# A change to a kernel

A Trainium2 kernel in Tile for eight cores. Each change is traced through the code before it is run; then its result is given, and at the end why.

## The inputs

From the reference program:

~~~python
D_MODEL = 1024
BATCH = 1
SEQ = 256
DEPTH = 4
GRID_W = 64
CTX_LEN = 256
N_MIXERS = 3
N_HEADS = 16
HEAD_DIM = D_MODEL // N_HEADS
WIN_H = 8
WIN_W = 16
CONV_W = 3
POOL_WINDOWS = (2, 4, 8, 16)
N_POOL_GROUPS = len(POOL_WINDOWS)
POOL_GC = D_MODEL // N_POOL_GROUPS
D_FF = ((8 * D_MODEL // 3 + 255) // 256) * 256
N_MOD = 6
EPS = 1e-6
N_LAYERS_A = (DEPTH + 2) // 3
N_LAYERS_B = (DEPTH + 1) // 3
N_LAYERS_C = DEPTH // 3
kernel_name = "hybrid_natten_shortconv_pool_dit"
_drawn_inputs = setup_float32
def setup_float32(seed: int = 0) -> dict:
    key = jax.random.key(0)
    ks = jax.random.split(key, 20)
    D, F = D_MODEL, D_FF
    f32 = jnp.float32
    def nrm(k, shape, s):
        return jax.random.normal(k, shape, f32) * s
    return {
        "x": nrm(ks[0], (BATCH, SEQ, D), 1.0),
        "c": nrm(ks[1], (BATCH, D), 1.0),
        "ctx": nrm(ks[2], (BATCH, CTX_LEN, D), 1.0),
        "c_ctx": nrm(ks[3], (D,), 1.0),
        "adaln_w": nrm(ks[4], (DEPTH, D, N_MOD * D), 0.5 * D ** -0.5),
        "adaln_b": nrm(ks[5], (DEPTH, N_MOD * D), 0.02),
        "norm_mix_g": 1.0 + nrm(ks[6], (DEPTH, D), 0.05),
        "norm_ffn_g": 1.0 + nrm(ks[7], (DEPTH, D), 0.05),
        "ffn_w1": nrm(ks[8], (DEPTH, D, F), D ** -0.5),
        "ffn_w3": nrm(ks[9], (DEPTH, D, F), D ** -0.5),
        "ffn_w2": nrm(ks[10], (DEPTH, F, D), F ** -0.5),
        "na_w_qkv": nrm(ks[11], (N_LAYERS_A, D, 3 * D), D ** -0.5),
        "na_w_o": nrm(ks[12], (N_LAYERS_A, D, D), D ** -0.5),
        "na_rpb": nrm(ks[13], (N_LAYERS_A, N_HEADS, 2 * WIN_H - 1, 2 * WIN_W - 1), 0.2),
        "sc_w_in": nrm(ks[14], (N_LAYERS_B, D, 3 * D), D ** -0.5),
        "sc_conv_w": nrm(ks[15], (N_LAYERS_B, CONV_W, D), CONV_W ** -0.5),
        "sc_w_out": nrm(ks[16], (N_LAYERS_B, D, D), D ** -0.5),
        "pool_w": nrm(ks[17], (N_LAYERS_C, N_POOL_GROUPS, POOL_GC, POOL_GC), POOL_GC ** -0.5),
        "pool_scale": 1.0 + nrm(ks[18], (N_LAYERS_C, D), 0.1),
        "final_g": 1.0 + nrm(ks[19], (D,), 0.05),
    }
def setup_float32(seed=0):
    import zlib
    import numpy as np
    out = dict(_drawn_inputs(seed))
    spreads = {}
    factors = {'na_rpb': 8.0}
    for name, (base, spread) in spreads.items():
        noise = np.random.default_rng([zlib.crc32(name.encode()), seed]).standard_normal(out[name].shape)
        drawn = base * np.exp(spread * noise) if base else spread * noise
        out[name] = __import__('jax').numpy.asarray(drawn.astype(out[name].dtype))
    for name, factor in factors.items():
        out[name] = (out[name] * factor).astype(out[name].dtype)
    return out
def setup_inputs():
    return {k: jnp.asarray(v).astype(jnp.bfloat16) for k, v in setup_float32(0).items()}
~~~

## The kernel

This version passes the check below. Parts that the changes do not touch are left out, as marked.

~~~python
from concourse import mybir
import concourse.bass as bass
BF = mybir.dt.bfloat16
F32 = mybir.dt.float32
AL = mybir.AluOpType
AF = mybir.ActivationFunctionType
AX = mybir.AxisListType
GROUP = [list(range(8))]
S8 = ("core_a", "core_b", "hbm")
EPS = 1e-6
RS2 = (16 / 5) ** 2
T = 256
WINDOW = 5
NB = {"x": 2, "c": 2, "x0": 1, "x1": 1}
def home(s, t):
    return (s, t) if len(s) == 1 else ("x", int(s[1]))
def si_of(s):
    return 0 if s[0] == "x" else 1
def shifts(t):
    return 2 if t == 0 else 0
# ... lines 21 to 40 left out
def chain(a, b):
    yield from a
    return (yield from b)
def both(*gens):
    out, live = [None] * len(gens), list(enumerate(gens))
    while live:
        for i, g in list(live):
            try:
                next(g)
            except StopIteration as e:
                out[i] = e.value
                live.remove((i, g))
                continue
            yield
    return out
class K:
    def __init__(self, tc, ins, outs, pools):
        self.tc, self.nc, self.ins, self.outs = tc, tc.nc, ins, outs
        self.cst, self.wt, self.ex, self.ac, self.ps = pools
        self.n = 0
        self.cc, self.sems, self.wq, self.open = {}, {}, [], None
    def psum(self, shape, tag, dtype=F32):
        self.n += 1
        return self.ps.tile(shape, dtype, name=f"{tag}_{self.n}", tag=tag, bufs={"mm": 4, "big": 2, "msc": 2}[tag])
    def act(self, shape, tag, dtype=F32, bufs=None):
        self.n += 1
        kw = {} if bufs is None else {"bufs": bufs}
        return self.ac.tile(shape, dtype, name=f"{tag}_{self.n}", tag=tag, **kw)
    def raw(self, t):
        return t[:].bitcast(mybir.dt.int32)
    def chan(self, stream, outs, ring=None):
        self.shut(True)
        outs = list(outs)
        block = self.tc.collective(replica_groups=GROUP, shared_outs=[t[:] for t in outs], sems=ring or len(outs), stream=stream)
        cc = block.__enter__()
        self.open = stream, block, cc, outs
        self.cc[stream] = cc
        self.sems[stream] = list(cc.sems)[-len(outs):]
    def shut(self, wait):
        if self.open:
            _, block, cc, outs = self.open
            if wait:
                cc.wait_entry_barrier(synchronizes=[t[:] for t in outs])
            block.__exit__(None, None, None)
            self.open = None
    def exch(self, out, src, pattern, kind, stream):
        self.send(self.cc[stream], out, src, pattern, kind, stream)
        if self.open and self.open[0] == stream:
            self.shut(False)
    def send(self, cc, out, src, pattern, kind, stream):
        r = self.sems[stream].pop(0)
        inc = cc.remote_dma_broadcast_einops(self.raw(out), self.raw(src), remote_sem=r, **{kind: pattern})
        cc.wait_inc(r, inc, acquire=[out[:]])
    def gbuf(self, kind, s, t):
        self.n += 1
        w = 128 if kind in ("Go", "Z") else 130 + shifts(t)
        hs, ht = home(s, t)
        tag = "G2" if kind == "Gf" else kind
        return self.ex.tile([128, 8, w], BF, name=f"{kind}{s}_{self.n}", tag=f"{tag}{ht}_{hs}", bufs=2 if tag in ("Gm", "G2") else 1)
    def wdma(self, out, in_):
# ... lines 101 to 104 left out
        self.wq.append(i)
    def setup(self):
        nc, ins, cst = self.nc, self.ins, self.cst
# ... lines 108 to 110 left out
        self.adw = {}
        cT = cst.tile([128, 2], BF, name="cT")
        self.xl = {s: cst.tile([128, 2, 128], BF, name=f"xl_{s}") for s in "cx"}
# ... lines 114 to 123 left out
        self.W["qkv0"] = self.load_cols("wqkv0", ins["na_w_qkv"][0], 4, (1,))
# ... lines 125 to 131 left out
        self.W["qkv0"].update(self.load_cols("wqkv0", ins["na_w_qkv"][0], 4, (0, 2)))
# ... lines 133 to 139 left out
        idb = cst.tile([128, 128], BF, name="idb")
        nc.vector.tensor_copy(idb[:], idf[:])
# ... lines 142 to 145 left out
        self.idf, self.idb, self.ones = idf, idb, ones
        th = cst.tile([128, 2], F32, name="cth")
        nc.scalar.activation(th[:], cT[:], AF.Tanh, scale=0.5)
        hc = cst.tile([128, 2], F32, name="chalf")
        nc.vector.tensor_scalar(hc[:], cT[:], 0.5, None, AL.mult)
        sc = cst.tile([128, 2], BF, name="silu_c")
        nc.vector.scalar_tensor_tensor(sc[:], th[:], 1.0, hc[:], AL.add, AL.mult)
# ... lines 153 to 157 left out
    def residual_in(self, s):
        nc = self.nc
        pt = self.psum([128, 2, 128], "msc", BF)
        for t in range(2):
            nc.tensor.transpose(pt[:, t, :], self.xl[s][:, t, :], self.idb[:])
        yield
        for t in range(2):
            xt = self.act([128, 128], f"xT{t}_{s}", bufs=3)
            nc.vector.tensor_copy(xt[:], pt[:, t, :])
            self.xT[s, t] = xt[:]
            yield
    def vectors(self, V, n):
        nc, cst = self.nc, self.cst
        vps = self.psum([128, n], "msc", BF)
        nc.tensor.transpose(vps[:], V[:, :], self.idb[0:n, 0:n])
# ... lines 173 to 176 left out
    def vec2(self):
# ... lines 178 to 180 left out
        for i in range(3):
            self.nc.vector.tensor_scalar(self.taps[:, i, :], self.idb[:], self.VT2[:, 5 + i:6 + i], None, AL.mult)
        yield
    def load_adaln(self, l, a, b):
        d = self.adw.setdefault(l, {})
        for j in range(a, b):
            d[j] = self.wt.tile([128, 1024], BF, name=f"adw{l}_{j}", tag="adw", bufs=8)
# ... lines 188 to 190 left out
    def adaln(self, l, j0, j1):
        nc, n, adw = self.nc, (j1 - j0) * 2, self.adw[l]
        ps = self.psum([128, 8, n], "msc")
        for c in range(8):
            for j in range(j0, j1):
                nc.tensor.matmul(ps[:, c, (j - j0) * 2:(j - j0) * 2 + 2], lhsT=adw[j][:, c * 128:(c + 1) * 128],
                                 rhs=self.sc[:], start=True, stop=True)
        yield
        snd = self.ex.tile([128, 8, n], F32, name=f"mods{l}_{j0}")
        nc.vector.tensor_copy(snd[:], ps[:])
        rcv = self.modr[(l, j0)]
        self.exch(rcv, snd, "R p S f -> S p R f", "rearrange", "m")
# ... lines 203 to 206 left out
    def adaln_recv(self, l, j0, j1):
        nc, rcv, M = self.nc, self.modr[(l, j0)], self.M[l]
        nc.vector.tensor_reduce(M[:, j0:j1, :].rearrange("p j s -> p (j s)"), rcv[:].rearrange("p r n -> p n r"), axis=AX.X, op=AL.add)
        yield
        for s in range(2):
            nc.vector.tensor_tensor(M[:, j0:j1, s], M[:, j0:j1, s], self.VT[:, 4 + l * 6 + j0:4 + l * 6 + j1], AL.add)
        yield
        A = self.A[l]
        for jj in (1, 4):
            if j0 <= jj < j1:
                g = self.VT if jj == 1 else self.VT2
                nc.vector.tensor_scalar(A[:, jj, :], M[:, jj, :], 1.0, g[:, l:l + 1], AL.add, AL.mult)
        if j0 <= 5 < j1:
            nc.vector.tensor_scalar(A[:, 5, :], M[:, 5, :], 0.5, None, AL.mult)
        if l == 2 and j0 <= 2 < j1:
            nc.vector.tensor_scalar(A[:, 2, :], M[:, 2, :], self.VT2[:, 8:9], None, AL.mult)
# ... lines 223 to 247 left out
    def load_ffn(self, l):
        nc = self.nc
        w1 = self.wt.tile([128, 8, 352], BF, name=f"w1_{l}", tag="w1", bufs=2)
        w3 = self.wt.tile([128, 8, 352], BF, name=f"w3_{l}", tag="w3", bufs=2)
        w2 = self.wt.tile([128, 3, 1024], BF, name=f"w2_{l}", tag="w2", bufs=2)
        for h in range(4):
            for w, nm in ((w1, "ffn_w1"), (w3, "ffn_w3")):
                self.wdma(w[:, 2 * h:2 * h + 2, :], self.ins[nm][l, 256 * h:256 * h + 256].rearrange("(k p) c -> p k c", p=128))
        for k in range(3):
            m = 128 if k < 2 else 96
            for h in range(2):
                self.wdma(w2[0:m, k, 512 * h:512 * h + 512], self.ins["ffn_w2"][l, 128 * k:128 * k + m, 512 * h:512 * h + 512])
        return w1, w3, w2
    def bias_consts(self):
# ... lines 262 to 264 left out
        for half, dr0 in ((0, 5), (1, 4)):
            src = bass.AP(tensor=h[:, :, :, :].tensor, offset=dr0 * 31 - 48, ap=[[1, 64], [465, 4], [1, 219]])
            self.wdma(raw[half * 64:(half + 1) * 64], src)
        self.mask = mask = self.cst.tile([128, 64], BF, name="wmask")
        nc.gpsimd.memset(mask[:], 0.0)
        for half in range(2):
            m = mask[half * 64:(half + 1) * 64]
# ... lines 272 to 277 left out
        for half in range(2):
            fs = flip[:, half * 64:(half + 1) * 64]
            nc.gpsimd.affine_select(out=fs, in_=fs, compare_op=AL.not_equal, fill=1.0, base=-63 - 64 * half,
# ... lines 281 to 283 left out
    def biases(self):
        for lh in range(4):
            r = self.raw_b[:, lh, :]
            win = bass.AP(tensor=r.tensor, offset=r.offset, ap=[list(r.ap[0]), [31, 6], [1, 64]])
            self.nc.vector.tensor_tensor(self.B[:, lh], win, self.mask[:].unsqueeze(1).to_broadcast([128, 6, 64]), AL.add)
            yield
            if lh == 1:
                yield from self.pool_matrix()
    def pool_consts(self):
        nc, cst = self.nc, self.cst
        self.df = cst.tile([128, 2, T], F32, name="pm_d")
        nc.gpsimd.iota(self.df[:], pattern=[[-128, 2], [1, T]], base=0, channel_multiplier=-1, allow_small_or_imprecise_dtypes=True)
        self.ed = cst.tile([128, 2, 8], F32, name="pm_e")
        for i, (b, st) in enumerate(((0, 1), (8, -1))):
            nc.gpsimd.iota(self.ed[:, i, :], pattern=[[st, 8]], base=b, channel_multiplier=0, allow_small_or_imprecise_dtypes=True)
    def pool_scalars(self):
        nc, cst = self.nc, self.cst
        vp = nc.vector.partition_id()
        self.grp = vp // 2
        tab = cst.tile([128, 4, 4], F32, name="pm_tab")
        for w in range(4):
            h = float(1 << w)
            for i, v in enumerate((h, 1 - h, 2 * h, 0.5 / h)):
                nc.gpsimd.memset(tab[:, w, i:i + 1], v)
        self.tab = tab
    def pool_matrix(self):
        nc, cst = self.nc, self.cst
        self.pm_h = h = cst.tile([128, 4], F32, name="pm_h")
        nc.vector.tensor_copy(h[:].unsqueeze(1), self.tab[:, bass.ds(self.grp, 1), :])
        self.PM = cst.tile([128, 2, T], BF, name="PM")
        cnt = cst.tile([128, 2, 8], F32, name="pm_c")
        self.pm_i = inv = cst.tile([128, T], F32, name="pm_i")
        nc.vector.tensor_scalar(cnt[:], self.ed[:], h[:, 0:1], h[:, 2:3], AL.add, AL.min)
        nc.vector.tensor_copy(inv[:, 8:T - 8], h[:, 3:4].to_broadcast([128, T - 16]))
        nc.vector.reciprocal(inv[:, 0:8], cnt[:, 0, :])
        nc.vector.reciprocal(inv[:, T - 8:T], cnt[:, 1, :])
        yield
        for t in range(2):
            yield from self.pool_rows(t)
    def pool_rows(self, t):
        nc, h, inv = self.nc, self.pm_h, self.pm_i
        a = self.act([128, T], "pm_a", bufs=1)
        b = self.act([128, T], "pm_b", bufs=1)
        nc.vector.scalar_tensor_tensor(a[:], self.df[:, t, :], h[:, 0:1], inv[:], AL.is_le, AL.mult)
        yield
        nc.vector.scalar_tensor_tensor(b[:], self.df[:, t, :], h[:, 1:2], a[:], AL.is_ge, AL.mult)
        yield
        d, e = t * 128, (1 - t) * 128
# ... lines 332 to 346 stand in the diff
        nc.scalar.activation(sq[:], xT, AF.Square)
        yield
        if scale is not None:
            nc.vector.tensor_scalar(P[:, 0:128], xT, scale, None, AL.mult)
            yield
        return sq
    def norm_send(self, kind, s, t, P, sq):
        nc = self.nc
        pss = self.psum([128, 1], "msc")
        nc.tensor.matmul(pss[:], lhsT=sq[:], rhs=self.ones[:], start=True, stop=True)
        yield
        c = 128 + shifts(t)
        nc.vector.tensor_scalar(P[:, c:c + 2].bitcast(F32), pss[:], RS2 / 1024, RS2 * EPS / 8, AL.mult, AL.add)
        G = self.dst[s, kind].pop(0)
        self.exch(G, P, "R p f -> S p R f", "repeat", s)
        yield
        return G
    def rs_col(self, G):
        nc, I32 = self.nc, mybir.dt.int32
        nt = len(G)
        m = self.act([128, nt], "rs_m", bufs=4)
        for t, g in enumerate(G):
            c = 128 + shifts(t)
            nc.vector.tensor_reduce(m[:, t:t + 1], g[:, :, c:c + 2].bitcast(F32).rearrange("p r t -> p t r"), axis=AX.X, op=AL.add)
            yield
        yi = self.act([128, nt], "rs_y", I32, bufs=4)
        nc.vector.tensor_scalar(yi[:], m[:].bitcast(I32), -0.5, float(0x5F3759DF), AL.mult, AL.add)
        yield
        y = yi[:].bitcast(F32)
        q = self.act([128, nt], "rs_q", bufs=4)
        nc.vector.tensor_tensor(q[:], y, y, AL.mult)
        yield
        v = self.act([128, nt], "rs_v", bufs=4)
        nc.vector.scalar_tensor_tensor(v[:], q[:], -1.0, m[:], AL.mult, AL.mult)
        yield
        p = self.act([128, nt], "rs_p", bufs=4)
        nc.vector.scalar_tensor_tensor(p[:], v[:], 4.2, v[:], AL.add, AL.mult)
        yield
        p2 = self.act([128, nt], "rs_p2", bufs=4)
        nc.vector.scalar_tensor_tensor(p2[:], p[:], 7.0, v[:], AL.add, AL.mult)
        yield
        rs = self.act([128, nt], "rs", bufs=6)
        nc.vector.scalar_tensor_tensor(rs[:], p2[:], 7.0, y, AL.add, AL.mult)
        yield
        return rs
    def rs_row(self, rs):
        nc, nt = self.nc, rs.shape[1]
        rp = self.psum([128, nt, 128], "msc")
        for t in range(nt):
            nc.tensor.matmul(rp[:, t, :], lhsT=rs[:, t:t + 1].to_broadcast([128, 128]), rhs=self.idf[:], start=True, stop=True)
        yield
        R = self.act([128, nt, 128], "R", bufs=4)
        nc.scalar.copy(R[:], rp[:])
        yield
        return R
    def proj(self, G, w_of, M=128):
        nc = self.nc
        ps = self.psum([128, len(G), 130], "mm")
        for t, g in enumerate(G):
            n = 128 + shifts(t)
            for k in range(8):
                nc.tensor.matmul(ps[0:M, t, 0:n], lhsT=w_of(k), rhs=g[:, k, 0:n], start=(k == 0), stop=(k == 7))
            yield
        return ps
    def tok(self, ps, M=128):
        return ps[0:M, :, 0:128]
    def shift(self, ps, s, M=128, scale=None):
        c = 128 + si_of(s)
        b = self.act([128, 1], "b", bufs=12)
        if scale is None:
            self.nc.scalar.copy(b[0:M, :], ps[0:M, 0, c:c + 1])
        else:
            self.nc.scalar.activation(b[0:M, :], ps[0:M, 0, c:c + 1], AF.Copy, scale=scale)
        return b
    def qk(self, ps, R, s, nm):
        nc = self.nc
        f = 0.125 if nm == "q" else 1.0
        t = self.act([128, 2, 128], "qk_t", bufs=3)
        nc.vector.tensor_tensor(t[:], self.tok(ps), R[:], AL.mult)
        yield
        b = self.shift(ps, s, scale=f)
        o = self.act([128, T], f"{nm}_{s}", BF, bufs=1)
        nc.scalar.activation(o[:], t[:].rearrange("p a b -> p (a b)"), AF.Identity, bias=b[:], scale=f)
        yield
        return o
# ... lines 432 to 437 stand in the diff
        R = yield from self.rs_row(rs)
        for nm in ps:
            d[nm] = yield from self.qk(ps[nm], R, s, nm)
        pv = self.psum([128, 3, 128], "mm")
        for t in (2, 0, 1):
            for k in range(8):
                lhs = G[t][:, k, 0:128] if t < 2 else G[0][:, k, c:c + 1].to_broadcast([128, 128])
                nc.tensor.matmul(pv[:, t, :], lhsT=lhs, rhs=w[2][:, k, :], start=(k == 0), stop=(k == 7))
            yield
        vb = self.act([128, 128], "vb", bufs=2)
        nc.scalar.copy(vb[:], pv[:, 2, :])
        yield
        d["v"] = v = self.act([128, 2, 128], f"v_{s}", BF, bufs=1)
# ... lines 451 to 460 stand in the diff
                hs = slice(h * 64, (h + 1) * 64)
                key = (h, t) if nb == 2 else h
                if key not in tiles:
                    tiles[key] = self.psum([128, 2, T], "mm")
                S = tiles[key]
                for j, kv in enumerate(kvs):
                    b = lbias is not None and j == 0
                    slot = S[:, j if nb == 2 else t, :]
                    nc.tensor.matmul(slot, lhsT=q[hs, t * 128:(t + 1) * 128], rhs=kv["k"][hs, :], start=True, stop=not b)
                    if b:
                        d0 = 2 - 2 * t
# ... lines 472 to 480 stand in the diff
        nc.vector.tensor_reduce(nm[:], S, axis=AX.X, op=AL.max, negate=True)
        yield
        P = self.act([128, W], "P", BF, bufs=4)
        sm = self.act([128, 1], "psumr", bufs=4)
        nc.scalar.activation(P[:], S, AF.Exp, bias=nm[:], accum_out=sm[:])
        yield
        r = self.act([128, 1], "rcp", bufs=4)
        nc.vector.reciprocal(r[:], sm[:])
        yield
        Pn = self.act([128, W], "Pn", BF, bufs=4)
# ... lines 491 to 530 stand in the diff
    def residual(self, ps, gate, s, t):
        hs, ht = home(s, t)
        xn = self.act([128, 128], f"xT{ht}_{hs}", bufs=3)
        self.nc.vector.scalar_tensor_tensor(xn[:], ps, gate, self.xT[s, t], AL.mult, AL.add)
        self.xT[s, t] = xn[:]
    def ffn(self, l, s, G):
        nc, nb = self.nc, NB[s]
        w1, w3, w2 = self.W[f"f{l}"]
        rows = (128, 128, 96)
        own = s if nb == 2 else "xc"[int(s[1])]
        a = [self.act([128, nb, 128], f"a{i}_{own}", BF, bufs=1) for i in range(3)]
        wide = [128, nb, 128]
        def gate_a(i, p1, p3):
            m = rows[i]
            t1 = self.act(wide, f"t1_{own}", bufs=2)
            nc.vector.tensor_tensor(t1[0:m], self.tok(p1, m), R[0:m], AL.mult)
            yield
            t3 = self.act(wide, f"t3_{own}", bufs=2)
            nc.vector.tensor_tensor(t3[0:m], self.tok(p3, m), R[0:m], AL.mult)
            yield
            b1, hb = self.shift(p1, s, m), self.shift(p1, s, m, 0.5)
            h1 = self.act(wide, f"h1_{own}", BF, bufs=2)
            nc.scalar.activation(h1[0:m], t1[0:m], AF.Identity, bias=b1[0:m])
            yield
            th = self.act(wide, f"th_{own}", bufs=2)
            nc.scalar.activation(th[0:m], t1[0:m], AF.Tanh, bias=hb[0:m], scale=0.5)
            yield
            b3 = self.shift(p3, s, m)
            h3 = self.act(wide, f"h3_{own}", BF, bufs=2)
            nc.scalar.activation(h3[0:m], t3[0:m], AF.Identity, bias=b3[0:m])
            yield
            return h1, h3, th
        def gate_b(i, h1, h3, th):
            m = rows[i]
            g = self.act(wide, f"g_{own}", BF, bufs=2)
            nc.vector.tensor_tensor(g[0:m], h1[0:m], h3[0:m], AL.mult)
            yield
            nc.vector.scalar_tensor_tensor(a[i][0:m], th[0:m], 1.0, g[0:m], AL.add, AL.mult)
            yield
        def half(i, j):
# ... lines 571 to 576 stand in the diff
        R = R[:]
        ga = yield from gate_a(0, p, q)
        p = yield from half(1, 0)
        q = yield from half(1, 1)
        gb = yield from gate_a(1, p, q)
        yield from gate_b(0, *ga)
        p = yield from half(2, 0)
# ... lines 584 to 627 stand in the diff
        wide = [128, 2, 128]
        tcv = self.act(wide, f"t1_{s}", bufs=2)
        nc.vector.tensor_tensor(tcv[:], self.tok(pc), R[:], AL.mult)
        yield
        tv = self.act(wide, f"t3_{s}", bufs=2)
        nc.vector.tensor_tensor(tv[:], self.tok(pv), R[:], AL.mult)
        yield
        bc, bv = self.shift(pc, s), self.shift(pv, s)
        gc = self.act(wide, f"h1_{s}", BF, bufs=2)
        nc.scalar.activation(gc[:], tcv[:], AF.Identity, bias=bc[:])
        yield
        cv = self.act([128, T + 2], "cv", BF, bufs=2)
        nc.vector.memset(cv[:, 0:1], 0.0)
        nc.vector.memset(cv[:, T + 1:T + 2], 0.0)
        flat = "p a b -> p (a b)"
        nc.vector.scalar_tensor_tensor(cv[:, 1:T + 1], tv[:].rearrange(flat), bv[:], gc[:].rearrange(flat), AL.add, AL.mult)
        yield
        pb = yield from self.proj(G, lambda k: win[0][:, k, :])
        tb = self.act(wide, f"th_{s}", bufs=2)
        nc.vector.tensor_tensor(tb[:], self.tok(pb), R[:], AL.mult)
        yield
# ... lines 649 to 663 stand in the diff
        for t in range(2):
            us.append(self.act([128, 2, 128], f"usel{t}", BF, bufs=2))
            nc.vector.tensor_copy(us[t][:], G[t][:, bass.ds(self.grp * 2, 2), 0:128])
            yield
        rs = yield from self.rs_col(G)
        pz = self.psum([128, 2, 128], "msc")
        for t in range(2):
            for k in range(2):
                nc.tensor.matmul(pz[:, t, :], lhsT=us[t][:, k, :], rhs=self.W["pw"][:, k, :], start=(k == 0), stop=(k == 1))
            yield
        z = []
        for t in range(2):
# ... lines 676 to 686 stand in the diff
        P = self.ex.tile([128, 132], BF, name=f"Pf{s}", tag=f"P{ht}_{hs}", bufs=2)
        nc.vector.memset(P[:, 128:130], 0.0)
        yield
        yield from self.ffn_sum(3, s, t)
        sq = yield from self.norm_a(s, t, P, None)
        u = self.act([128, 128], "uf", BF, bufs=2)
        nc.vector.tensor_scalar(u[:], self.xT[s, t], self.VT2[:, 4:5], None, AL.mult)
        yield
        pt = self.psum([128, 128], "big", BF)
        nc.tensor.transpose(pt[:], u[:], self.idb[:])
        yield
        nc.vector.tensor_copy(P[:, 0:128], pt[:])
        yield
        G = yield from self.norm_send("Gf0", s, t, P, sq)
        rs = yield from self.rs_col([G])
        O = self.ex.tile([128, 8, 128], BF, name=f"O{t}{s}", tag=f"Y{ht}_c", bufs=1)
        nc.vector.tensor_scalar(O[:, 0:6], G[:, 0:6, 0:128], rs[:], None, AL.mult)
        yield
        nc.scalar.activation(O[:, 6:8], G[:, 6:8, 0:128], AF.Copy, scale=rs[:])
        nc.sync.dma_start(out=self.outs[0][0, ht * 128:(ht + 1) * 128, :], in_=O[:].rearrange("p r f -> p (r f)"))
        yield
    def phase(self, i, s):
        kinds = (("Gm",), ("Go", "G2", "Z", "Gm"), ("Go", "G2", "Z", "Gm", "G2"), ("Z", "Gm"), ("Go",), ("G2", "Z", "Gf"))[i]
        outs = []
        for k in kinds:
            for t in range(NB[s]):
                G = self.gbuf(k, s, t)
                self.dst.setdefault((s, f"{k}{t}"), []).append(G)
# ... lines 715 to 777 stand in the diff
        yield
        self.load1f()
        yield
        self.load2()
        yield
        self.load3()
        yield
    def warm(self, n):
        ps = self.psum([128, 512], "msc")
        for _ in range(n):
# ... lines 788 to 794 stand in the diff
            for _ in range(n):
                next(self.gen[name])
    def load1(self):
        self.load_adaln(1, 0, 6)
        self.W["win"] = self.load_cols("win", self.ins["sc_w_in"][0], 4, (1, 2, 0))
        self.W["o1"] = self.load_o("wout", self.ins["sc_w_out"][0])
    def load1f(self):
        self.W["f1"] = self.load_ffn(1)
    def load2(self):
        self.load_adaln(2, 0, 6)
        self.W["pw"] = self.cst.tile([128, 2, 128], BF, name="pw")
        self.wdma(self.W["pw"][:], self.ins["pool_w"][0, 0].rearrange("(k p) c -> p k c", p=128))
        self.W["f2"] = self.load_ffn(2)
    def load3(self):
        self.load_adaln(3, 0, 6)
        self.W["qkv3"] = self.load_cols("wqkv1", self.ins["na_w_qkv"][1], 4, (1, 2, 0))
        self.W["o3"] = self.load_o("wo1", self.ins["na_w_o"][1])
# ... lines 812 to 818 stand in the diff
                     for k, n in (((0, 0), 2), ((0, 2), 4), ((1, 0), 6), ((2, 0), 6), ((3, 0), 6))}
        self.chan("m", self.modr.values(), ring=72)
        self.setup()
        self.load_adaln(0, 2, 6)
# ... lines 823 to 841 stand in the diff
def kernel(tc, ins, outs):
    with tc.sbuf_pool(name="cst", bufs=1) as cst, tc.sbuf_pool(name="wt", bufs=1) as wt, \
            tc.sbuf_pool(name="ex", bufs=1) as ex, tc.sbuf_pool(name="ac", bufs=2) as ac, \
            tc.psum_pool(name="ps", bufs=1) as ps:
        E = mybir.EngineType
        with tc.manual_schedule(engines={E.PE, E.Activation, E.DVE, E.Pool}):
            K(tc, ins, outs, (cst, wt, ex, ac, ps)).run()
~~~

## The check

Each version is built for the chip and then run in the instruction-level simulator with its race detector on. The run must end, and the outputs must be finite and agree with the reference within bounds. A version can fail by a data race, a semaphore race, a deadlock, NaN or inf, wrong values, a read of memory that it has not written, or a refusal by the build. The simulator fills memory that was never written with NaN and refuses most reads of bytes that still belong to an earlier tile. Tile gives a tile its slot at its first write; tiles of one tag take their slots in the order in which the code first writes them, while other ready work may be reordered; a deadlock over slots is found when the kernel is built.

## Change 1, to the kernel above

~~~diff
--- before.py
+++ after.py
@@ -332,15 +332,13 @@
         nc.vector.tensor_tensor(self.PM[:, t, d:d + 128], b[:, d:d + 128], self.idf[:], AL.subtract)
         nc.vector.tensor_copy(self.PM[:, t, e:e + 128], b[:, e:e + 128])
         yield
-    def norm_prep(self, l, half, s):
-        out = []
-        for t in range(NB[s]):
-            hs, ht = home(s, t)
-            P = self.ex.tile([128, 130 + shifts(t)], BF, name=f"P{l}{half}{s}{t}", tag=f"P{ht}_{hs}", bufs=2)
-            if shifts(t):
-                self.nc.vector.tensor_copy(P[:, 128:130], self.M[l][:, 3 * half, :])
-            out.append(P)
-        return out
+    def norm_prep(self, l, half, s, t):
+        hs, ht = home(s, t)
+        P = self.ex.tile([128, 130 + shifts(t)], BF, name=f"P{l}{half}{s}{t}", tag=f"P{ht}_{hs}", bufs=2)
+        if shifts(t):
+            self.nc.vector.tensor_copy(P[:, 128:130], self.M[l][:, 3 * half, :])
+        yield
+        return P
     def norm_a(self, s, t, P, scale):
         nc, xT = self.nc, self.xT[s, t]
         sq = self.act([128, 128], "xsq", BF, bufs=4)
@@ -432,6 +430,8 @@
     def qkv(self, l, s, G, d):
         nc, c, w = self.nc, 128 + si_of(s), self.W[f"qkv{l}"]
         ps = {"k": (yield from self.proj(G, lambda k: w[1][:, k, :]))}
+        if "q" in d:
+            yield from self.phase(4 if l else 1, s)
         rs = yield from self.rs_col(G)
         if "q" in d:
             ps["q"] = yield from self.proj(G, lambda k: w[0][:, k, :])
@@ -451,10 +451,9 @@
         for t in range(2):
             nc.vector.scalar_tensor_tensor(v[:, t, :], pv[:, t, :], rs[:, t:t + 1], vb[:], AL.mult, AL.add)
             yield
-    def scores(self, q, kvs, lbias):
+    def scores(self, q, kvs, lbias, out):
         nc = self.nc
         nb = len(kvs)
-        out = {}
         tiles = {}
         for t in range(2):
             for h in range(2):
@@ -472,9 +471,9 @@
                         nc.tensor.matmul(slot, lhsT=self.flip[:], rhs=self.B[:, lbias * 2 + h, d0:d0 + 4, :].rearrange("p a b -> p (a b)"), start=False, stop=True)
                 out[h, t] = S[:] if nb == 2 else S[:, t, :]
                 yield
-        return out
     def softmax(self, S, W):
         nc = self.nc
+        S = S()
         if W == 512:
             S = S.rearrange("p a b -> p (a b)")
         nm = self.act([128, 1], "nmax", bufs=4)
@@ -491,40 +490,38 @@
         nc.vector.tensor_scalar(Pn[:], P[:], r[:], None, AL.mult)
         yield
         return Pn
-    def attend(self, s, l, kvs, lbias):
+    def attend(self, s, l, kvs, t):
         nc = self.nc
         nk = 2 * len(kvs)
-        S = yield from self.scores(kvs[0]["q"], kvs, lbias)
-        self.Go[s] = []
-        for t in range(2):
-            Pn = yield from both(*(self.softmax(S[h, t], nk * 128) for h in range(2)))
-            PT = []
-            for h in range(2):
-                tp = self.psum([128, nk, 128], "big", BF)
-                for k in range(nk):
-                    nc.tensor.transpose(tp[:, k, :], Pn[h][:, k * 128:(k + 1) * 128], self.idb[:])
-                yield
-                PT.append(self.act([128, nk, 128], f"PT{h}", BF, bufs=2))
-                (nc.scalar.copy if t == 0 or h == 0 else nc.vector.tensor_copy)(PT[h][:], tp[:])
-                yield
-            po = self.psum([128, 128], "msc")
-            for h in range(2):
-                hs = slice(h * 64, (h + 1) * 64)
-                for k in range(nk):
-                    nc.tensor.matmul(po[hs, :], lhsT=kvs[k // 2]["v"][:, k % 2, hs], rhs=PT[h][:, k, :], start=(k == 0), stop=(k == nk - 1))
-            yield
-            o = self.ex.tile([128, 128], BF, name=f"o{l}_{s}{t}", tag=f"o{t}_{s}", bufs=2)
-            nc.vector.tensor_copy(o[:], po[:])
-            self.o_send(o, s, t)
-            yield
+        S = self.S[s, l]
+        Pn = yield from both(*(self.softmax(lambda h=h: S[h, t], nk * 128) for h in range(2)))
+        PT = []
+        for h in range(2):
+            tp = self.psum([128, nk, 128], "big", BF)
+            for k in range(nk):
+                nc.tensor.transpose(tp[:, k, :], Pn[h][:, k * 128:(k + 1) * 128], self.idb[:])
+            yield
+            PT.append(self.act([128, nk, 128], f"PT{h}", BF, bufs=2))
+            (nc.scalar.copy if h == 0 or nk == 4 and t == 0 else nc.vector.tensor_copy)(PT[h][:], tp[:])
+            yield
+        po = self.psum([128, 128], "msc")
+        for h in range(2):
+            hs = slice(h * 64, (h + 1) * 64)
+            for k in range(nk):
+                nc.tensor.matmul(po[hs, :], lhsT=kvs[k // 2]["v"][:, k % 2, hs], rhs=PT[h][:, k, :], start=(k == 0), stop=(k == nk - 1))
+        yield
+        o = self.ex.tile([128, 128], BF, name=f"o{l}_{s}{t}", tag=f"o{t}_{s}", bufs=2)
+        nc.vector.tensor_copy(o[:], po[:])
+        self.o_send(o, s, t)
+        yield
     def o_send(self, o, s, t):
         G = self.dst[s, f"Go{t}"].pop(0)
-        self.Go[s].append(G)
+        self.Go[s, t] = G
         self.exch(G, o, "R p f -> S p R f", "repeat", s)
     def out_proj(self, w, gate, s, t):
         ps = self.psum([128, 128], "msc")
         for k in range(8):
-            self.nc.tensor.matmul(ps[:], lhsT=w[:, k, :], rhs=self.Go[s][t][:, k, :], start=(k == 0), stop=(k == 7))
+            self.nc.tensor.matmul(ps[:], lhsT=w[:, k, :], rhs=self.Go[s, t][:, k, :], start=(k == 0), stop=(k == 7))
         yield
         self.residual(ps[:], gate, s, t)
         yield
@@ -571,6 +568,8 @@
             m, w = rows[i], (w1, w3)[j]
             return self.proj(G, lambda k: w[:, k, i * 128:i * 128 + m], m)
         p = yield from half(0, 0)
+        if l == 2:
+            yield from self.phase(3, s)
         rs = yield from self.rs_col(G)
         q = yield from half(0, 1)
         R = yield from self.rs_row(rs)
@@ -584,44 +583,46 @@
         q = yield from half(2, 1)
         yield from gate_b(1, *gb)
         ga = yield from gate_a(2, p, q)
-        banks = [[self.psum([128, 4, 128], tag) for tag in ("big", "mm")] for _ in range(nb)]
-        def down(t, b, kts):
-            for o in range(4):
-                mt = b * 4 + o
-                for kt in kts:
-                    m = rows[kt]
-                    nc.tensor.matmul(banks[t][b][:, o, :], lhsT=w2[0:m, kt, mt * 128:(mt + 1) * 128], rhs=a[kt][0:m, t, :],
-                                     start=(kt == 0 and o == 0), stop=(kt == 2 and o == 3))
+        self.down[s] = [[self.psum([128, 4, 128], tag) for tag in ("big", "mm")] for _ in range(nb)], a, w2
         for t in range(nb):
             for b in range(2):
-                down(t, b, (0, 1))
+                self.down_part(s, t, b, (0, 1))
                 yield
         yield from gate_b(2, *ga)
-        self.Z[s] = []
-        for t in range(nb):
-            hs, ht = home(s, t)
-            Y = self.ex.tile([128, 8, 128], BF, name=f"Y{l}{s}{t}", tag=f"Y{ht}_{hs}", bufs=1)
-            for b in range(2):
-                down(t, b, (2,))
+    def down_part(self, s, t, b, kts):
+        banks, a, w2 = self.down[s]
+        for o in range(4):
+            mt = b * 4 + o
+            for kt in kts:
+                m = (128, 128, 96)[kt]
+                self.nc.tensor.matmul(banks[t][b][:, o, :], lhsT=w2[0:m, kt, mt * 128:(mt + 1) * 128], rhs=a[kt][0:m, t, :],
+                                      start=(kt == 0 and o == 0), stop=(kt == 2 and o == 3))
+    def ffn_send(self, l, s, t):
+        nc = self.nc
+        hs, ht = home(s, t)
+        Y = self.ex.tile([128, 8, 128], BF, name=f"Y{l}{s}{t}", tag=f"Y{ht}_{hs}", bufs=1)
+        for b in range(2):
+            self.down_part(s, t, b, (2,))
+            yield
+            (nc.scalar.copy, nc.vector.tensor_copy)[b](Y[:, 4 * b:4 * b + 4, :], self.down[s][0][t][b][:])
+            if b == 0:
                 yield
-                (nc.scalar.copy, nc.vector.tensor_copy)[b](Y[:, 4 * b:4 * b + 4, :], banks[t][b][:])
-                if b == 0:
-                    yield
-            Z = self.dst[s, f"Z{t}"].pop(0)
-            self.exch(Z, Y, "R p S f -> S p R f", "rearrange", s)
-            self.Z[s].append(Z)
-            yield
+        Z = self.dst[s, f"Z{t}"].pop(0)
+        self.exch(Z, Y, "R p S f -> S p R f", "rearrange", s)
+        self.Z[s, t] = Z
+        yield
     def ffn_sum(self, l, s, t):
         nc, si = self.nc, si_of(s)
         ps = self.psum([128, 128], "msc")
         for k in range(8):
-            nc.tensor.matmul(ps[:], lhsT=self.idb[:], rhs=self.Z[s][t][:, k, :], start=(k == 0), stop=(k == 7))
+            nc.tensor.matmul(ps[:], lhsT=self.idb[:], rhs=self.Z[s, t][:, k, :], start=(k == 0), stop=(k == 7))
         yield
         self.residual(ps[:], self.A[l][:, 5, si:si + 1], s, t)
         yield
     def conv(self, G, s, win):
         nc = self.nc
         pc = yield from self.proj(G, lambda k: win[1][:, k, :])
+        yield from self.phase(2, s)
         rs = yield from self.rs_col(G)
         pv = yield from self.proj(G, lambda k: win[2][:, k, :])
         R = yield from self.rs_row(rs)
@@ -649,15 +650,16 @@
         bb = self.shift(pb, s)
         yield
         pt = self.psum([128, T], "msc")
+        self.cv[s] = tb, bb, pt
         for i in range(3):
             nc.tensor.matmul(pt[:], lhsT=self.taps[:, i, :], rhs=cv[:, i:i + T], start=(i == 0), stop=(i == 2))
         yield
-        self.Go[s] = []
-        for t in range(2):
-            o = self.ex.tile([128, 128], BF, name=f"oc_{s}{t}", tag=f"o{t}_{s}", bufs=2)
-            nc.vector.scalar_tensor_tensor(o[:], tb[:, t, :], bb[:], pt[:, t * 128:(t + 1) * 128], AL.add, AL.mult)
-            self.o_send(o, s, t)
-            yield
+    def conv_out(self, s, t):
+        tb, bb, pt = self.cv[s]
+        o = self.ex.tile([128, 128], BF, name=f"oc_{s}{t}", tag=f"o{t}_{s}", bufs=2)
+        self.nc.vector.scalar_tensor_tensor(o[:], tb[:, t, :], bb[:], pt[:, t * 128:(t + 1) * 128], AL.add, AL.mult)
+        self.o_send(o, s, t)
+        yield
     def poolmix(self, G, s):
         nc, si = self.nc, si_of(s)
         us = []
@@ -676,11 +678,10 @@
             z.append(self.act([128, 128], f"z{t}", BF, bufs=2))
             nc.scalar.activation(z[t][:], pz[:, t, :], AF.Copy, scale=rs[:, t:t + 1])
             yield
-        ps = self.psum([128, T], "msc")
+        self.pooled[s] = ps = self.psum([128, T], "msc")
         for t in range(2):
             nc.tensor.matmul(ps[:], lhsT=z[t][:], rhs=self.PM[:, t, :], start=(t == 0), stop=(t == 1))
         yield
-        return ps
     def final(self, s, t):
         nc = self.nc
         hs, ht = home(s, t)
@@ -715,63 +716,66 @@
                 outs.append(G)
         self.chan(s, outs)
         yield
-    def norm(self, kind, s, P, scale, before):
-        G = []
-        sq = yield from both(*(chain(before(t), self.norm_a(s, t, P[t], scale)) for t in range(NB[s])))
-        for t in range(NB[s]):
-            G.append((yield from self.norm_send(f"{kind}{t}", s, t, P[t], sq[t])))
-        return G
+    def norm(self, kind, l, s, t, P, scale, before):
+        yield from before
+        sq = yield from self.norm_a(s, t, P, scale)
+        self.G[s, kind, l][t] = yield from self.norm_send(f"{kind}{t}", s, t, P, sq)
     def stream(self, s):
-        si = si_of(s)
         yield from self.phase(0, s)
         yield from self.residual_in(s)
         for l in range(4):
-            last = l == 3
-            M, A = self.M[l], self.A[l]
             yield f"L{l}"
-            P = self.norm_prep(l, 0, s)
-            yield
-            before = (lambda t: self.ffn_sum(l - 1, s, t)) if l else (lambda t: iter(()))
-            G = yield from self.norm("Gm", s, P, A[:, 1, si:si + 1], before)
+            G = self.G[s, "Gm", l]
             if l in (0, 3):
-                kv = self.kv.setdefault(l, {})
-                d = kv.setdefault(s, {})
-                if not (last and s == "c"):
-                    yield from self.phase(4 if last else 1, s)
+                d = self.kv[l, s]
+                if l == 0 or s == "x":
                     d["q"] = None
                 yield from self.qkv(l, s, G, d)
-                if last and s == "c":
-                    return
-                yield from self.attend(s, l, [d, kv["c"]] if s == "x" else [d], l // 3 if s == "x" else None)
-                if last:
+                if l == 0 or s == "x":
+                    yield from self.scores(d["q"], self.kvs(l, s), l // 3 if s == "x" else None, self.S[s, l])
+                if l:
                     return
             elif l == 1:
-                yield from self.phase(2, s)
                 yield from self.conv(G, s, self.W["win"])
+            else:
+                yield from self.poolmix(G, s)
             yield f"O{l}"
-            P = self.norm_prep(l, 1, s)
-            yield
-            if l == 2:
-                ps = yield from self.poolmix(G, s)
-                def before(t):
-                    self.residual(ps[:, t * 128:(t + 1) * 128], A[:, 2, si:si + 1], s, t)
-                    yield
-            else:
-                before = lambda t: self.out_proj(self.W[f"o{l}"], M[:, 2, si:si + 1], s, t)
-            G = yield from self.norm("G2", s, P, A[:, 4, si:si + 1], before)
-            if l == 2:
-                yield from self.phase(3, s)
-            yield from self.ffn(l, s, G)
-    def block(self, t):
-        s = f"x{t}"
+            yield from self.ffn(l, s, self.G[s, "G2", l])
+    def kvs(self, l, s):
+        return [self.kv[l, "x"], self.kv[l, "c"]] if s == "x" else [self.kv[l, "c"]]
+    def pool_out(self, s, t):
+        self.residual(self.pooled[s][:, t * 128:(t + 1) * 128], self.A[2][:, 2, si_of(s):si_of(s) + 1], s, t)
+        yield
+    def block(self, s, t):
+        si = si_of(s)
+        for l in range(4):
+            M, A = self.M[l], self.A[l]
+            P = yield from self.norm_prep(l, 0, s, t)
+            yield from self.norm("Gm", l, s, t, P, A[:, 1, si:si + 1], self.ffn_sum(l - 1, s, t) if l else ())
+            yield f"g{l}"
+            if l == 3 and s == "c":
+                return
+            if l in (0, 3):
+                yield from self.attend(s, l, self.kvs(l, s), t)
+            elif l == 1:
+                yield from self.conv_out(s, t)
+            if l == 3:
+                break
+            P = yield from self.norm_prep(l, 1, s, t)
+            before = self.pool_out(s, t) if l == 2 else self.out_proj(self.W[f"o{l}"], M[:, 2, si:si + 1], s, t)
+            yield from self.norm("G2", l, s, t, P, A[:, 4, si:si + 1], before)
+            yield f"o{l}"
+            yield from self.ffn_send(l, s, t)
+        yield from self.tail(f"x{t}", t)
+    def tail(self, s, t):
         M, A = self.M[3], self.A[3]
         yield from self.phase(5, s)
-        P = self.norm_prep(3, 1, s)
-        yield
+        P = yield from self.norm_prep(3, 1, s, 0)
         self.xT[s, 0] = self.xT["x", t]
-        self.Go[s] = [self.Go["x"][t]]
-        G = yield from self.norm("G2", s, P, A[:, 4, 0:1], lambda _: self.out_proj(self.W["o3"], M[:, 2, 0:1], s, 0))
-        yield from self.ffn(3, s, G)
+        self.Go[s, 0] = self.Go["x", t]
+        yield from self.norm("G2", 3, s, 0, P, A[:, 4, 0:1], self.out_proj(self.W["o3"], M[:, 2, 0:1], s, 0))
+        yield from self.ffn(3, s, self.G[s, "G2", 3])
+        yield from self.ffn_send(3, s, 0)
         yield from self.final(s, 0)
     def loads(self):
         self.load1()
@@ -788,7 +792,7 @@
             self.nc.tensor.matmul(ps[:], lhsT=self.idb[:], rhs=self.hotw[:], start=True, stop=True)
     def ordered(self, text):
         for tok in text.split():
-            name, n = tok[:-len(tok.lstrip("abclwxyz"))], int(tok.lstrip("abclwxyz"))
+            name, n = tok[:-len(tok.lstrip("abcdelwxyz"))], int(tok.lstrip("abcdelwxyz"))
             if name == "w":
                 self.warm(n)
                 continue
@@ -812,7 +816,10 @@
         self.W["f3"] = self.load_ffn(3)
     def run(self):
         nc, cst, ins = self.nc, self.cst, self.ins
-        self.dst, self.W, self.kv, self.Go, self.Z = {}, {}, {}, {}, {}
+        self.dst, self.W, self.Go, self.Z, self.cv, self.pooled, self.down = {}, {}, {}, {}, {}, {}, {}
+        self.G = {(s, k, l): [None] * NB[s] for s in NB for k in ("Gm", "G2") for l in range(4)}
+        self.kv = {(l, s): {} for l in (0, 3) for s in "cx"}
+        self.S = {(s, l): {} for s in "cx" for l in (0, 3)}
         self.M = [cst.tile([128, 6, 2], F32, name=f"M{l}") for l in range(4)]
         self.A = [cst.tile([128, 6, 2], F32, name=f"A{l}") for l in range(4)]
         self.modr = {k: self.ex.tile([128, 8, n * 2], F32, name=f"modr{k[0]}_{k[1]}")
@@ -823,19 +830,11 @@
         self.bias_consts()
         self.W["o0"] = self.load_o("wo0", ins["na_w_o"][0])
         self.W["f0"] = self.load_ffn(0)
-        self.gen = {"c": self.stream("c"), "x": self.stream("x"), "y": self.block(0), "z": self.block(1),
+        self.gen = {"c": self.stream("c"), "x": self.stream("x"), "d": self.block("c", 0), "e": self.block("c", 1), "y": self.block("x", 0), "z": self.block("x", 1),
                     "a": self.adalns(), "b": self.biases(), "l": self.loads()}
         self.ordered("""
-            c1 a2 c1 x1 w1 c2 a2 c1 w4 a2 c3 a1 c3 x1 a1 c1 x1 w1 x1 c1 a1 x2 c1 a1 c1 x1 c2 x4 c4 x1 c2 x1 c5 x1 c2 x1 c4 a1 c2 x1 c1 x6 c2 b1 c3 x1
-            c1 w1 c1 w1 c2 b1 x1 a1 l2 b1 c1 a1 x2 c2 x1 c1 x2 c2 b1 c1 b1 x1 b1 c4 x1 c1 a1 c1 b1 x1 c1 b1 c1 w2 x1 c1 b1 c1 x1 c2 a2 w1 x1 b1 x1 w1
-            x1 c4 x2 b1 w2 c2 x1 c1 x2 c1 x4 c4 x2 w1 x2 c2 x1 w2 x1 c1 x1 c4 x2 c1 x3 a1 c4 x2 c1 x1 c1 x1 c2 x1 c4 a1 x5 c1 a1 x2 c2 x1 c3 x1 a1 c3
-            a1 c5 x1 c2 x2 c2 x1 c3 x1 c2 x1 c1 x1 c1 x4 c4 x2 c6 x1 a2 c1 x7 c1 x1 c2 x2 c2 x1 c3 x3 c1 x8 c1 x6 c4 x1 c1 x1 c1 x2 c2 x3 c2 x1 c1 x4
-            c1 x5 c4 x1 c1 x1 c2 x2 c2 x3 c1 x1 l1 c2 x3 c1 x1 c1 x1 c3 x1 c1 x3 c1 x3 c1 x1 c1 x2 c1 x1 c3 a1 x4 a1 x1 c3 x2 c1 x3 c5 x1 a1 c2 x2 c3
-            x7 c10 x1 c1 x1 c1 x2 c1 x1 c11 x2 c2 x1 c1 x2 c5 x1 c1 x5 c4 x1 c2 x2 c6 x1 c2 x1 c1 x2 c1 x6 c5 x1 c1 x2 c1 x4 a1 x1 c1 x6 c1 a1 x4 c1
-            x1 c4 x3 c1 x2 c1 x3 c3 x3 c1 x2 c2 x6 a1 c4 x1 c6 x3 c2 x2 l1 c2 a1 c1 x1 a1 c4 x2 c4 w1 c1 x1 c1 x1 c1 x4 c1 x1 c4 x2 c2 x3 c4 x3 c5 x1
-            c1 x1 c3 x1 c2 x1 c1 x2 c1 x2 c1 x1 c1 x4 c2 a1 c4 x3 c1 x1 c2 x2 c1 x3 c1 x2 c2 x1 c6 x3 c1 x1 c1 x1 c2 x7 c1 x1 c1 x1 c1 x1 c1 x1 c1 x7
-            c1 a1 x2 c1 x2 a1 c1 x2 c1 x2 c1 x8 c2 x5 c5 x3 c2 x2 c1 x5 c1 x2 c6 w1 c2 x1 c1 x1 y2 x1 z2 x2 w1 x5 c1 x4 c6 a1 c1 x11 c1 x16 w7 c1 x29
-            y28 z15 w2 y1 z1 y2 z7 y1 z1 y1 z4 y2 z1 w2 z4 y3 z1 y1 z1 y1 z1 y1 z2 y2 z2 y4 z5 y1 z1 y1 z1 y1 z1 y2 z1 w2 y5 z8 y8 z7 y1 z2
+            a8 b11 c5 x5 d6 e6 y6 z6 c30 a9 l1 a6 l1 d22 e22 c48 d12 e12 x30 y22 z22 x48 y12 z12 l1 a6 c25 d9 e9 c48 d12 e12 x25 y9 z9 x48 y12 z12 l1
+            a6 c16 d7 e7 c49 d12 e12 x16 y7 z7 x49 y12 z12 c20 x29 y82 z82
         """)
         for g in self.gen.values():
             assert next(g, 0) == 0
~~~

### Trace

1. The diff, in order.
 - `norm_prep`, `norm`, `attend`, `o_send`, `out_proj`, `ffn_sum` work on one token tile `t`.
 - `qkv`, `conv` and `ffn` (l == 2) now open the next channel after their first projection.
 - `scores` fills the dict `self.S[s, l]`; `softmax` takes a callable.
 - `ffn` ends before the third down block; `ffn_send` finishes it from `self.down`.
 - `conv_out` and `pool_out` read `self.cv` and `self.pooled`.
 - Generators d, e, y, z are per-tile blocks that end in `tail`; the order string is new.

2. Does every block step find its operand already made? `stream`: `phase(0)` 1, `residual_in` 3, `L0` 1, so `c5`. Block: `norm_prep` 1, `norm_a` 2, `norm_send` 2, `g0` 1, so `d6`. Then `c30`: k projection 2, phase 1, `rs_col` 8, q 2, `rs_row` 2, two `qk` 4, pv 3, vb 1, v 2, scores 4, `O0` 1, in all 30. `d22`: softmax pair 8, PT 4, po 1, send 1, prep 1, out_proj 2, norm 4, `o0` 1. Each phase of work therefore ends on its marker before the consumer starts.

3. The middle and last trips. `c48`: projections 12, `rs_col` 8, `rs_row` 2, three `gate_a` 15, three `gate_b` 6, down 4, `L1` 1, total 48. `d12`: `ffn_send` 4, prep 1, `ffn_sum` 2, norm 4, `g1` 1. `d9` and `d7` fit conv and pool. `c49` is 48 plus phase 3. `c20` is the l = 3 qkv without q; `x29` is 25 plus 4. `y82`: 14 + 1 + 1 + 2 + 4 + 38 + 4 + 18 = 82. The closing `assert next(g, 0) == 0` finds these generators finished.

4. Does a dictionary get read under a missing name? `self.G` has entries for all of `NB`, including `x0`, `x1`, and `norm` stores `[t]` before `ffn` or `qkv` receives the list. `self.kv[l, s]` exists, and q, k, v are filled by `qkv`. `kvs(0, "x")` needs c's k and v; `c30` precedes `x30`. `self.S[s, l]` is filled by `scores` before `d22`/`y22`; the default `h=h` binds each head properly. `tail` sets `Go["x1", 0]` from `Go["x", 1]` and `xT` likewise. `()` works in `yield from before` at l = 0.

5. Channel semaphores: `self.sems[stream]` is replaced at each `chan`. Could unused ones be lost? Phase 0 supplies two Gm, both popped by d6 and e6 before `c30`. Phase 1 supplies Go, G2, Z, Gm for l = 0 and the l = 1 Gm, all popped before conv opens phase 2. Phase 2 gives Go, G2, Z, Gm, G2, emptied by `d7 e7`; phase 3 follows inside the l = 2 ffn. Phase 4 gives x only Go, popped in attend. Every list is empty when replaced.

6. Receive buffers. Go and Z have one slot; Gm and G2 two. Does a channel advertise a slot still being read? At phase 2 the old Go was read by `out_proj(0)` and Z by `ffn_sum(0)`, both earlier. Gm for l = 2 reuses l = 0's slot while conv still reads l = 1's. The second G2 of phase 2 reuses l = 0's, whose ffn is over. Phase 3's Gm takes l = 1's slot, also finished. In `tail`, G2 and Gf take the two slots whose l = 1 and l = 2 readers came earlier. The opened block is closed by the first send of its stream or by the next `chan` with `shut(True)`; `c5 x5` takes the latter path.

7. PSUM lifetimes grow; can one tag deadlock? The conv `pt` stays in one of two "msc" slots through `d9 e9`, and `pooled` through `d7 e7`. In `d9` the `out_proj` tile uses the other slot, is read by `residual`, and then `pss` takes it. At most two are live. The down banks use two "big" and two "mm" while `norm` uses only "msc".

8. The tightest case is the end: `x29` writes four "mm" score tiles, `y82` reads the two for t = 0, and the two for t = 1 stay until `z82`. Inside y's `ffn`, p and q of i = 0 occupy the two free slots; `gate_a(0)` reads both, shifts included, before `half(1, 0)`. The same holds for i = 1 and i = 2, and the one "mm" down bank is written after `gate_a(2)`. Live count never exceeds 4. This would jam under strict rotation, but slots are drawn from a free pool, so released ones serve. z's softmax precedes its own ffn.

9. PSUM banks: could two engines meet in one? The c score bank holds t = 0 and t = 1, but all its matmuls precede attend, and its readers on VectorE and ScalarE are ordered by tile dependencies. `down_part(..., (2,))` and its copy are ordered by tile dependencies; the start flag is only on the first matmul of each bank. As the Trainium skill's PSUM page says, `first_mm` clears bits over a whole bank's quadrants, so that single start is a form that works here.

10. SBUF carriers: `tb` (tag `th_c`, 2 slots), `bb` (tag "b", 12) and the `a` tiles (one slot) have no later writer of their tag before `conv_out` or `ffn_send`. `o` and `P` have two slots each.

11. Weights and modulation. The four `l1` call load1, load1f, load2, load3. load2 reuses f0's slots after `z12` finishes w2 of layer 0; load3 reuses f1's after layer 1. The adw tiles for layers 1, 2, 3 each precede an `a6`, and M[l] is read after that `a6`. `b11` is 4 + 1 + 6. `adalns` and the callers of `pool_scalars` are left out; the counts 8 + 9 and 6 look complete, but cannot be confirmed.

12. Engines: the PT copies read PSUM from ScalarE or VectorE, both legal. No new operand shape appears, and no tag grows.

13. Forecast: no fault met. The riskiest new access is the t = 1 score tiles held across y's whole ffn; it closes because `gate_a` reads p and q before the next `half`, leaving two free "mm" slots. The remaining risk is that slot policy and the unprinted `adalns`. A pass is expected.

Verdict before the run: it passes the check (chance of passing: 83 in 100).

### Result

The version passed the check.

## Why change 1 passed

A near version deadlocked:

~~~text
concourse.bass_interp.DeadlockException: Deadlock detected!
Tile adw1_4_682 (needed by I-683, InstDMACopy from kernel.py::101) is waiting for a slot of tag 'adw' of pool 'wt' (bufs=8); all of that tag's slots are held by adw0_2_207, adw0_3_210, adw0_4_213, adw0_5_216, adw1_0_670, adw1_1_673, adw1_2_676, adw1_3_679.
Tile mm_86_612 (needed by I-613, InstMatmult from kernel.py::468) is waiting for a slot of tag 'mm' of pool 'ps' (bufs=4); all of that tag's slots are held by mm_50_472, mm_51_474, mm_84_604, mm_85_608.
If the tiles on a line above must be live at the same time, raise bufs= for their tag or give some of them another tag.
[cut]
~~~

From that version to this one:

~~~diff
--- before.py
+++ after.py
@@ -834,6 +834,6 @@
                     "a": self.adalns(), "b": self.biases(), "l": self.loads()}
         self.ordered("""
-            a8 b11 c5 x5 d6 e6 c30 y6 z6 x30 a9 l1 a6 l1 d22 e22 c48 y22 z22 x48 l1 a6 d12 e12 c25 y12 z12 x25 d9 e9 c48 y9 z9 x48 l1 a6 d12 e12 c16
-            y12 z12 x16 d7 e7 c49 y7 z7 x49 d12 e12 c20 y12 z12 x29 y82 z82
+            a8 b11 c5 x5 d6 e6 y6 z6 c30 a9 l1 a6 l1 d22 e22 c48 d12 e12 x30 y22 z22 x48 y12 z12 l1 a6 c25 d9 e9 c48 d12 e12 x25 y9 z9 x48 y12 z12 l1
+            a6 c16 d7 e7 c49 d12 e12 x16 y7 z7 x49 y12 z12 c20 x29 y82 z82
         """)
         for g in self.gen.values():
~~~

The easiest break is the PSUM tag "mm", which has four slots. In `scores`, stream c has one block, so `key` is `h` and it makes two score tiles. Stream x has two blocks, so `key` is `(h, t)` and it makes four. Both sets stay live until `attend` reads them, and `attend` now runs in the separate generators d, e, y and z. Only the order string decides which comes first.

The passing string has `c30 a9 l1 a6 l1 d22 e22 c48 d12 e12 x30`. `d22 e22` read c's two score tiles, and `d12 e12` read the two "mm" down banks of `c48`. `x30` then has all four slots.

The near version has `c30 y6 z6 x30 ... d22 e22`. Its message shows `mm_86_612` waiting while `mm_50_472`, `mm_51_474`, `mm_84_604` and `mm_85_608` hold the slots. Counted from the diff's hunk headers, line 468 is the first matmul of `scores`. The names 50, 51 and 84, 85, 86 are consecutive values of `self.n`, as only `scores` allocates them, so the holders are c's two score tiles and x's first two. Their readers are issued after the blocked `x30` matmul. The `adw1_4_682` line likely follows from it, since `a9` also comes after `x30`.

The deciding rule comes from the message: a tile waits while all slots of its tag are held, here with the releasing reads later in the order.

On a chip. No chip run of this version is shown, and a pass in the simulator leaves that open.

The trace in hindsight. The forecast was right. Step 8 came nearest: it counted "mm" slots at `x29`, `y82` and `z82`, and its count of four holds. No step tested the layer 0 handover, where c's two score tiles must be read before `x30` asks for four; step 2 only showed that `d22` follows `c30`.

Step 5 is false in "Phase 1 supplies Go, G2, Z, Gm for l = 0 and the l = 1 Gm": its tuple `("Go", "G2", "Z", "Gm")` holds one Gm, the one for l = 1, and l = 0's came from phase 0. The conclusion that the lists empty stands. Step 1 is also false in saying that d, e, y and z all "end in `tail`": `block` returns at `if l == 3 and s == "c"`, so d and e never reach `tail`, and only y and z do.

The step counts 30, 22, 48, 12, 25, 9, 16, 7, 49, 20, 29 and 82 recount correctly. Step 11 rested on the left-out `adalns`; the pass settles that doubt for the simulator.

To carry over. When a change moves the readers of score tiles into separate generators ordered by a string, count the live tiles of each PSUM tag at every handover between streams, and check that the releasing reads are issued before the next allocation needs the slots.
